# A change to a kernel

A Trainium2 kernel in Tile for eight cores. Each change is traced through the code before it is run; then its result is given, and at the end why.

## The reference

~~~python
import jax, jax.numpy as jnp
from jax import lax
import numpy as np
D_MODEL = 1024
BATCH = 1
SEQ = 256
DEPTH = 2
CONV_CH = 512
CONV_K = 3
GLA_HEADS = 4
GLA_DK = 64
GLA_DV = 128
GLA_KW = GLA_HEADS * GLA_DK
GLA_VW = GLA_HEADS * GLA_DV
GLA_RANK = 16
GLA_TAU = 16.0
GLA_CHUNK = 64
N_BRANCH = 2
IN_SIZES = (CONV_CH, CONV_CH, CONV_CH, GLA_KW, GLA_KW, GLA_VW, GLA_VW, GLA_RANK, D_MODEL, D_MODEL)
IN_COLS = 3 * CONV_CH + 2 * GLA_KW + 2 * GLA_VW + GLA_RANK + 2 * D_MODEL
D_FF = 2816
N_EXPERTS = 8
TOP_K = 2
D_FF_EXPERT = 3584
N_DENSE = (DEPTH + 1) // 2
N_MOE = DEPTH // 2
EPS = 1e-6
kernel_name = "hybrid_conv_gla_moe_block"
def rmsnorm(x, g):
    xf = x.astype(jnp.float32)
    y = xf * lax.rsqrt(jnp.mean(xf * xf, axis=-1, keepdims=True) + EPS)
    return (y * g.astype(jnp.float32)).astype(x.dtype)
def short_conv(u, w):
    c = u.shape[-1]
    return lax.conv_general_dilated(u, w.astype(u.dtype)[:, None, :], window_strides=(1,),
                                    padding=[(CONV_K - 1, 0)],
                                    dimension_numbers=("NWC", "WIO", "NWC"),
                                    feature_group_count=c)
def gla(q, k, v, log_a):
    bn, t, h, dk = q.shape
    dv = v.shape[-1]
    L = GLA_CHUNK
    n = t // L
    def to_chunks(z):
        return z.astype(jnp.float32).reshape(bn, n, L, h, z.shape[-1]).transpose(1, 0, 3, 2, 4)
    qc, kc, vc, gc = (to_chunks(z) for z in (q * (dk ** -0.5), k, v, log_a))
    causal = jnp.tril(jnp.ones((L, L), dtype=bool))
    def step(S, inp):
        q_, k_, v_, g_ = inp
        b = jnp.cumsum(g_, axis=-2)
        o_inter = jnp.einsum("bhlk,bhkv->bhlv", q_ * jnp.exp(b), S)
        diff = b[:, :, :, None, :] - b[:, :, None, :, :]
        decay = jnp.exp(jnp.where(causal[:, :, None], diff, -jnp.inf))
        scores = jnp.einsum("bhik,bhjk,bhijk->bhij", q_, k_, decay)
        o = o_inter + jnp.einsum("bhij,bhjv->bhiv", scores, v_)
        b_last = b[:, :, -1:, :]
        S = jnp.exp(b_last[:, :, 0, :])[..., None] * S + jnp.einsum(
            "bhjk,bhjv->bhkv", k_ * jnp.exp(b_last - b), v_)
        return S, o
    S0 = jnp.zeros((bn, h, dk, dv), jnp.float32)
    _, o = lax.scan(step, S0, (qc, kc, vc, gc))
    return o.transpose(1, 0, 3, 2, 4).reshape(bn, t, h, dv)
def token_mixer(hn, w_in, w_a2, b_a, conv_w, gla_norm_g, w_branch, w_out):
    bn, t, _ = hn.shape
    p = hn @ w_in
    idx, acc = [], 0
    for s in IN_SIZES[:-1]:
        acc += s
        idx.append(acc)
    xc, gb_c, gc_c, q, k, v, g_out, a_low, gate_a, gate_b = jnp.split(p, idx, axis=-1)
    y_a = gb_c * short_conv(gc_c * xc, conv_w)
    log_a = jax.nn.log_sigmoid((a_low @ w_a2 + b_a).astype(jnp.float32)) / GLA_TAU
    o = gla(q.reshape(bn, t, GLA_HEADS, GLA_DK), k.reshape(bn, t, GLA_HEADS, GLA_DK),
            v.reshape(bn, t, GLA_HEADS, GLA_DV), log_a.reshape(bn, t, GLA_HEADS, GLA_DK))
    o = rmsnorm(o, gla_norm_g).astype(hn.dtype).reshape(bn, t, GLA_VW)
    y_b = o * jax.nn.silu(g_out)
    ya_d = y_a @ w_branch[0]
    yb_d = y_b @ w_branch[1]
    merged = jax.nn.sigmoid(gate_a) * ya_d + jax.nn.sigmoid(gate_b) * yb_d
    return merged @ w_out
def swiglu(h, w_gate, w_up, w_down):
    return (jax.nn.silu(h @ w_gate) * (h @ w_up)) @ w_down
def moe(h, w_router, w_gate, w_up, w_down):
    logits = (h @ w_router).astype(jnp.float32)
    top_l, top_i = lax.top_k(logits, TOP_K)
    top_w = jax.nn.softmax(top_l, axis=-1)
    gates = jnp.sum(jax.nn.one_hot(top_i, N_EXPERTS, dtype=jnp.float32) * top_w[..., None],
                    axis=-2).astype(h.dtype)
    y = jnp.zeros_like(h)
    for e in range(N_EXPERTS):
        y = y + gates[..., e:e + 1] * swiglu(h, w_gate[e], w_up[e], w_down[e])
    return y
def setup_float32(seed: int = 0) -> dict:
    key = jax.random.key(0)
    ks = jax.random.split(key, 24)
    f32 = jnp.float32
    def nrm(k, shape, fan_in):
        return jax.random.normal(k, shape, f32) * (fan_in ** -0.5)
    def gain(k, shape):
        return 1.0 + 0.02 * jax.random.normal(k, shape, f32)
    return {
        "x": jax.random.normal(ks[0], (BATCH, SEQ, D_MODEL), f32),
        "ln1_g": gain(ks[1], (DEPTH, D_MODEL)),
        "w_in": nrm(ks[2], (DEPTH, D_MODEL, IN_COLS), D_MODEL),
        "w_a2": nrm(ks[3], (DEPTH, GLA_RANK, GLA_KW), GLA_RANK),
        "b_a": 0.1 * jax.random.normal(ks[4], (DEPTH, GLA_KW), f32),
        "conv_w": nrm(ks[5], (DEPTH, CONV_K, CONV_CH), CONV_K),
        "gla_norm_g": gain(ks[6], (DEPTH, GLA_DV)),
        "w_branch": nrm(ks[7], (DEPTH, N_BRANCH, CONV_CH, D_MODEL), CONV_CH),
        "w_out": nrm(ks[8], (DEPTH, D_MODEL, D_MODEL), D_MODEL),
        "ln2_g": gain(ks[9], (DEPTH, D_MODEL)),
        "ffn_w_gate": nrm(ks[10], (N_DENSE, D_MODEL, D_FF), D_MODEL),
        "ffn_w_up": nrm(ks[11], (N_DENSE, D_MODEL, D_FF), D_MODEL),
        "ffn_w_down": nrm(ks[12], (N_DENSE, D_FF, D_MODEL), D_FF),
        "w_router": nrm(ks[13], (N_MOE, D_MODEL, N_EXPERTS), D_MODEL),
        "moe_w_gate": nrm(ks[14], (N_MOE, N_EXPERTS, D_MODEL, D_FF_EXPERT), D_MODEL),
        "moe_w_up": nrm(ks[15], (N_MOE, N_EXPERTS, D_MODEL, D_FF_EXPERT), D_MODEL),
        "moe_w_down": nrm(ks[16], (N_MOE, N_EXPERTS, D_FF_EXPERT, D_MODEL), D_FF_EXPERT),
        "final_g": gain(ks[17], (D_MODEL,)),
    }
def reference_float32(x, ln1_g, w_in, w_a2, b_a, conv_w, gla_norm_g, w_branch, w_out, ln2_g,
              ffn_w_gate, ffn_w_up, ffn_w_down, w_router, moe_w_gate, moe_w_up, moe_w_down,
              final_g):
    for l in range(DEPTH):
        x = x + token_mixer(rmsnorm(x, ln1_g[l]), w_in[l], w_a2[l], b_a[l], conv_w[l],
                            gla_norm_g[l], w_branch[l], w_out[l])
        h = rmsnorm(x, ln2_g[l])
        j = l // 2
        if l % 2 == 0:
            x = x + swiglu(h, ffn_w_gate[j], ffn_w_up[j], ffn_w_down[j])
        else:
            x = x + moe(h, w_router[j], moe_w_gate[j], moe_w_up[j], moe_w_down[j])
    return rmsnorm(x, final_g)
_drawn_inputs = setup_float32
def setup_float32(seed=0):
    import zlib
    import numpy as np
    out = dict(_drawn_inputs(seed))
    spreads = {}
    factors = {}
    for name, (base, spread) in spreads.items():
        noise = np.random.default_rng([zlib.crc32(name.encode()), seed]).standard_normal(out[name].shape)
        drawn = base * np.exp(spread * noise) if base else spread * noise
        out[name] = __import__('jax').numpy.asarray(drawn.astype(out[name].dtype))
    for name, factor in factors.items():
        out[name] = (out[name] * factor).astype(out[name].dtype)
    return out
def setup_inputs():
    return {k: jnp.asarray(v).astype(jnp.bfloat16) for k, v in setup_float32(0).items()}
def reference(**inputs):
    out = reference_float32(**{k: v.astype(jnp.float32) for k, v in inputs.items()})
    return jax.tree.map(lambda v: v.astype(jnp.bfloat16), out)
~~~

## The kernel

This version passes the check below.

~~~python
import numpy as np
import concourse.bass as bass
from concourse import mybir
BF = mybir.dt.bfloat16
F32 = mybir.dt.float32
I32 = mybir.dt.int32
AF = mybir.ActivationFunctionType
OP = mybir.AluOpType
AX = mybir.AxisListType
GROUP = [list(range(8))]
ALL8 = ("core_a", "core_b", "hbm")
TP4 = ("core_a", "core_b")
EPS = 1e-6
CLAMP = 1e17
LNEXP = "natural_log_exp_and_others"
SILU = "silu_and_others"
QUEUE_US = 3.2
def input_shard_spec():
    return {
        "w_a2": (None, None, TP4),
        "b_a": (None, TP4),
        "conv_w": (None, None, TP4),
        "w_branch": (None, None, None, ALL8),
        "w_out": (None, None, ALL8),
        "ffn_w_gate": (None, None, ALL8),
        "ffn_w_up": (None, None, ALL8),
        "ffn_w_down": (None, ALL8, None),
        "ln2_g": (None, ALL8),
        "w_router": (None, ALL8, None),
        "moe_w_gate": (None, "hbm", None, TP4),
        "moe_w_up": (None, "hbm", None, TP4),
        "moe_w_down": (None, "hbm", TP4, None),
    }
def kernel(tc, ins, outs):
    import ml_dtypes
    nc = tc.nc
    V, S, T, P = nc.vector, nc.scalar, nc.tensor, nc.gpsimd
    bf = ml_dtypes.bfloat16
    pid = nc.partition_id()
    head = pid // 2
    half = pid % 2
    ident_np = np.eye(128, dtype=np.float32)
    tri_np = np.triu(np.ones((128, 128), np.float32))
    m0_np = np.concatenate([tri_np, np.ones((128, 128), np.float32)], 1)
    sel_np = np.zeros((128, 2, 32), np.float32)
    for p in range(128):
        for t in range(2):
            sel_np[p, t, 2 * (p % 16) + t] = 1.0
    cbf_np = np.concatenate(
        [ident_np, m0_np, np.triu(np.ones((128, 128), np.float32), 1),
         sel_np.reshape(128, 64)], 1).astype(bf)
    d_cbf = nc.inline_tensor(cbf_np, name="c_bf")
    NCB = cbf_np.shape[1]
    from contextlib import ExitStack
    es = ExitStack()
    cst = es.enter_context(tc.sbuf_pool(name="cst", bufs=1))
    wexp = es.enter_context(tc.sbuf_pool(name="wexp", bufs=7))
    cb = cst.tile([128, NCB], BF, name="cb")
    pairf = cst.tile([128, 4, 32], F32, name="pairf")
    pairb = cst.tile([128, 32], F32, name="pairb")
    identb = cb[:, 0:128]
    m0 = cb[:, 128:384]
    tri_s = cb[:, 384:512]
    sel = cb[:, 512:576].rearrange("p (t m) -> p t m", t=2)
    onesb = cst.tile([128, 128], BF, name="onesb")
    onesf = cst.tile([128, 128], F32, name="onesf")
    iota = cst.tile([128, 256], BF, name="iota")
    epst = cst.tile([128, 1], F32, name="epst")
    x_loc = cst.tile([128, 256], F32, name="x_loc")
    emat = cst.tile([128, 1024], BF, name="emat")
    fgb = cst.tile([128, 256], BF, name="fgb")
    V.memset(onesb[:], 1.0)
    V.memset(onesf[:], 1.0)
    V.memset(epst[:], EPS)
    NOSYNC = mybir.DependencyInfo(mybir.DependencyClass.NoSync, mybir.DependencyReason.DATA)
    def act_table(name, after):
        p = S.preload_act_table_set(name)
        tc.add_manual_dep(p.ins, after.ins.name, NOSYNC, reason="table switch behind its last user")
        return p
    class Exchange:
        def __init__(self, outs_):
            self.cm = tc.collective(replica_groups=GROUP, shared_outs=outs_, sems=len(outs_))
            self.cc = self.cm.__enter__()
            self.sems = list(self.cc.sems)
        def post(self, dst, src, **kw):
            sem = self.sems.pop(0)
            kw = kw or dict(repeat="R p f -> S p R f")
            return dst, sem, self.cc.remote_dma_broadcast_einops(dst, src, remote_sem=sem, **kw)
        def wait(self, posted):
            dst, sem, inc = posted
            self.cc.wait_inc(sem, inc, acquire=[dst])
        def send(self, dst, src, **kw):
            self.wait(self.post(dst, src, **kw))
        def close(self):
            self.cm.__exit__(None, None, None)
    wg_v = ins["moe_w_gate"][0].rearrange("e (k p) n -> e p k n", p=128)
    wu_v = ins["moe_w_up"][0].rearrange("e (k p) n -> e p k n", p=128)
    wd_v = ins["moe_w_down"][0].rearrange("e (k p) n -> e p k n", p=128)
    fp = ExitStack()
    fw = fp.enter_context(tc.sbuf_pool(name="fw", bufs=1))
    act = fp.enter_context(tc.sbuf_pool(name="act", bufs=1))
    ps = fp.enter_context(tc.psum_pool(name="ps", bufs=8))
    SYNC = mybir.DependencyInfo(mybir.DependencyClass.Sync, mybir.DependencyReason.DATA)
    issued = []
    def D(out, in_, us, limit=QUEUE_US):
        inst = nc.sync.dma_start(out=out, in_=in_).ins
        tot = us
        for prev, pus in reversed(issued):
            if limit is None:
                break
            if tot + pus > limit:
                tc.add_manual_dep(inst, prev.name, SYNC, reason="bounded load queue")
                break
            tot += pus
        issued.append((inst, us))
    def bank():
        return ps.tile([128, 2, 256], F32, name="bk")
    xt = act.tile([128, 2, 1024], BF, name="xt", tag="ag", bufs=4)
    xv = ins["x"][0].rearrange("(t p) d -> p t d", p=128)
    xl = act.tile([128, 2, 128], BF, name="xl")
    wi0 = fw.tile([128, 8, 656], BF, name="wi0")
    wb0 = fw.tile([128, 8, 128], BF, name="wb0")
    wo0 = fw.tile([128, 8, 128], BF, name="wo0")
    wf = fw.tile([128, 8, 704], BF, name="wf")
    wdn = fw.tile([128, 3, 1024], BF, name="wdn")
    wi1 = fw.tile([128, 8, 656], BF, name="wi1")
    wb1 = fw.tile([128, 8, 128], BF, name="wb1")
    wo1 = fw.tile([128, 8, 128], BF, name="wo1")
    wa2 = fw.tile([16, 2, 2, 64], BF, name="wa2")
    wa2r = fw.tile([16, 2, 64], BF, name="wa2r")
    wrb = fw.tile([128, 8], BF, name="wrb")
    veca = fw.tile([8, 128], BF, name="veca")
    vecb = fw.tile([8, 128], BF, name="vecb")
    vba = fw.tile([2, 128], BF, name="vba")
    vecc = fw.tile([3, 128], BF, name="vecc")
    sf = fw.tile([128, 21], F32, name="sf")
    role = fw.tile([128, 3], F32, name="role")
    V.memset(role[:, 0::2], 1.0)
    V.memset(role[:, 1:2], 0.0)
    def win(l):
        return ins["w_in"][l].rearrange("(k p) n -> p k n", p=128)
    P.dma_start(out=veca[0:8, :], in_=ins["ln1_g"][0].rearrange("(k p) -> k p", p=128))
    P.dma_start(out=identb, in_=d_cbf[:, 0:128])
    D(xt[:, 0, :], xv[:, 0, :], 0.8, None)
    D(xt[:, 1, :], xv[:, 1, :], 0.8, None)
    D(wi0[:, :, 640:656], win(0)[:, :, 3072:3088], 0.45, None)
    S.preload_act_table_set(LNEXP)
    for d in range(2):
        P.dma_start(out=vba[:, d * 64:d * 64 + 64], in_=ins["b_a"][:, :])
    P.dma_start(out=wa2r[:], in_=ins["w_a2"].rearrange("l r n -> r l n"))
    P.dma_start(out=vecb[0:6, :], in_=ins["conv_w"].rearrange("l t c -> (l t) c"))
    P.dma_start(out=vecb[6:8, :], in_=ins["gla_norm_g"][:, :])
    P.dma_start(out=cb[:, 128:NCB], in_=d_cbf[:, 128:NCB])
    P.dma_start(out=vecc[0:2, :], in_=ins["ln2_g"][:, :])
    P.dma_start(out=vecc[2:3, :], in_=ins["ln1_g"][1:2, bass.ds(pid * 128, 128)])
    P.dma_start(out=wrb[:], in_=ins["w_router"][0])
    def load_layer(l, wi, wb, wo, lim):
        w = win(l)
        if l == 1:
            D(wi[:, :, 640:656], w[:, :, 3072:3088], 0.45, lim)
        for c in range(2):
            D(wi[:, :, c * 64:c * 64 + 64],
              w[:, :, bass.ds(head * 64 + half * (head * 64 - 512 - 192 * c) + (1536 + 256 * c), 64)], 0.73, lim)
        for dst, off in ((256, head * 128 + half * -2560 + 2560), (128, head * 128 + half * -1536 + 2048)):
            for k in range(0, 8, 4):
                D(wi[:, k:k + 4, dst:dst + 128], w[:, k:k + 4, bass.ds(off, 128)], 0.73, lim)
        for j in range(2):
            for k in range(0, 8, 4):
                D(wi[:, k:k + 4, 384 + 128 * j:512 + 128 * j],
                  w[:, k:k + 4, bass.ds(pid * 128 + 3088 + 1024 * j, 128)], 0.73, lim)
        for r in range(2):
            D(wb[:, r::2, :], ins["w_branch"][l, 1 - r].rearrange("(h i) n -> i h n", i=128), 0.73, lim)
        for k in range(0, 8, 4):
            D(wo[:, k:k + 4, :], ins["w_out"][l].rearrange("(k p) n -> p k n", p=128)[:, k:k + 4, :],
              0.73, lim)
    load_layer(0, wi0, wb0, wo0, None)
    for q in range(4):
        D(fgb[q * 32:(q + 1) * 32, :],
          ins["final_g"][q * 256:(q + 1) * 256].unsqueeze(0).broadcast_to([32, 256]), 0.1)
    dcw = fw.tile([128, 2, 3, 128], BF, name="dcw")
    def conv_diag(l):
        for j in range(3):
            c = sf[:, 8 + 3 * l + j:9 + 3 * l + j]
            if l == 0:
                P.tensor_scalar(dcw[:, l, j, :], identb, c, None, OP.mult)
            else:
                S.mul(dcw[:, l, j, :], identb, c)
    for i, n in enumerate(("ffn_w_gate", "ffn_w_up")):
        for k in range(0, 8, 2):
            D(wf[:, k:k + 2, i * 352:(i + 1) * 352],
              ins[n][0].rearrange("(k p) n -> p k n", p=128)[:, k:k + 2, :], 0.55)
    for q in range(3):
        n = 128 if q < 2 else 96
        for c in range(0, 1024, 512):
            D(wdn[0:n, q, c:c + 512], ins["ffn_w_down"][0, q * 128:q * 128 + n, c:c + 512], 0.43)
    load_layer(1, wi1, wb1, wo1, QUEUE_US)
    g_f, g_m1, g_moe = sf[:, 18:19], sf[:, 20:21], sf[:, 19:20]
    P.iota(iota[:], pattern=[[1, 256]], base=0, channel_multiplier=0,
           allow_small_or_imprecise_dtypes=True)
    wtiles = {}
    def load_w(e, j, pool, lim=QUEUE_US):
        src = (wg_v, wu_v, wd_v)[j][e]
        w = pool.tile([128, 7168], BF, name="w", tag="w")
        w = w[:].rearrange("p (k n) -> p k n", n=src.shape[2])
        for k in range(src.shape[1]):
            D(w[:, k, :], src[:, k, :], 0.75, lim)
        wtiles[e, j] = w
    def rstd_from(ss, n, name, pool):
        l = pool.tile([128, n], F32, name=name + "l")
        r = pool.tile([128, n], F32, name=name + "r")
        S.activation(l[:], ss, AF.Ln, bias=epst[:], scale=1.0 / 1024.0)
        S.activation(r[:], l[:], AF.Exp, scale=-0.5)
        return r
    E = mybir.EngineType
    msched = tc.manual_schedule(engines={E.PE, E.Activation, E.DVE, E.Pool})
    msched.__enter__()
    wm = bank()
    def dummy(n):
        for _ in range(n):
            T.matmul(wm[:, 0, 0:128], lhsT=onesb[:], rhs=onesb[:], start=True, stop=True)
    roleg, rolec = role[:, bass.ds(half, 1)], role[:, bass.ds(half + 1, 1)]
    rs_ = fw.tile([128, 4], F32, name="rs_")
    V.tensor_scalar(rs_[:, 0:1], roleg, 0.125, None, OP.mult)
    V.tensor_scalar(rs_[:, 1:2], roleg, -0.5, None, OP.mult)
    V.tensor_copy(rs_[:, 2:3], rolec)
    V.tensor_copy(rs_[:, 3:4], roleg)
    role_g = rs_[:, 3:4]
    q_scale, n_scale, c_scale = rs_[:, 0:1], rs_[:, 1:2], rs_[:, 2:3]
    dummy(20)
    hT = act.tile([128, 8, 256], BF, name="hT0", tag="ag", bufs=4)
    ss0 = act.tile([128, 2], F32, name="ss0")
    junk = act.tile([128, 1024], BF, name="junk", tag="gs")
    def sumsq(t):
        S.activation(junk[:], xt[:, t, :], AF.Square, accum_out=ss0[:, t:t + 1])
    sumsq(0)
    pts = [[ps.tile([128, 8, 128], BF, name="bk") for _ in range(2)] for _ in range(2)]
    def transposes(t):
        for k in range(8):
            T.transpose(pts[t][k // 4][:, k % 4, :], xt[:, t, k * 128:(k + 1) * 128], identb)
    def scaled(t, b):
        V.tensor_tensor(hT[:, 4 * b:4 * b + 4, t * 128:t * 128 + 128], pts[t][b][:, 0:4, :],
                        sf[:, 4 * b:4 * b + 4].unsqueeze(2).broadcast_to([128, 4, 128]), OP.mult)
    pva = ps.tile([128, 8, 128], BF, name="bk")
    T.transpose(pva[:, 0, 0:8], veca[:], identb[0:8, 0:8])
    transposes(0)
    V.tensor_copy(sf[:, 0:8], pva[:, 0, 0:8])
    scaled(0, 0)
    scaled(0, 1)
    transposes(1)
    sumsq(1)
    for k in range(6, 8):
        S.mul(hT[:, k, 128:256], pts[1][1][:, k - 4, :], sf[:, k:k + 1])
    scaled(1, 0)
    V.tensor_tensor(hT[:, 4:6, 128:256], pts[1][1][:, 0:2, :],
                    sf[:, 4:6].unsqueeze(2).broadcast_to([128, 2, 128]), OP.mult)
    P.tensor_copy(wa2[:], wa2r[:].unsqueeze(2).broadcast_to([16, 2, 2, 64]))
    P.tensor_copy(xl[:], xt[:, :, bass.ds(pid * 128, 128)])
    dummy(10)
    def sigmoid3(out, in_, tmp):
        S.activation(tmp, in_, AF.Exp, scale=-1.0)
        S.activation(tmp, tmp, AF.Ln, bias=1.0)
        S.activation(out, tmp, AF.Exp, scale=-1.0)
    def warm(rhs, n):
        b = bank()
        k = rhs.shape[0]
        for _ in range(n):
            T.matmul(b[:, 0, :], lhsT=onesb[0:k, :], rhs=rhs, start=True, stop=True)
    def norm_begin(ag):
        if ag is None:
            sst = ss0
        else:
            sst = act.tile([128, 2], F32, name="sst")
            V.tensor_reduce(sst[:], ag[1][:].rearrange("p r t -> p t r"), axis=AX.X, op=OP.add)
        l = act.tile([128, 2], F32, name="rnl")
        r = act.tile([128, 2], F32, name="rnr")
        S.activation(l[:], sst[:], AF.Ln, bias=epst[:], scale=1.0 / 1024.0)
        S.activation(r[:], l[:], AF.Exp, scale=-0.5)
        dg = act.tile([128, 2, 128], F32, name="dg")
        V.tensor_tensor(dg[:], identb.unsqueeze(1).broadcast_to([128, 2, 128]),
                        r[:].unsqueeze(2).broadcast_to([128, 2, 128]), OP.mult)
        return l, dg
    def norm_bcast(dg):
        pr = bank()
        T.matmul(pr[:, 0, :], lhsT=onesf[:], rhs=dg[:].rearrange("p a b -> p (a b)"),
                 start=True, stop=True)
        return pr
    def norm_copy(pr):
        R = act.tile([128, 256], F32, name="R")
        S.copy(R[:], pr[:, 0, :])
        return R
    def send_norm(g, ex, ag, ags):
        pay = act.tile([128, 256], BF, name="pay")
        pss_ = act.tile([128, 2], F32, name="pss_")
        sq = act.tile([128, 256], BF, name="sqx")
        S.activation(sq[:], x_loc[:], AF.Square)
        V.tensor_scalar(pay[:], x_loc[:], g, None, OP.mult)
        pss = bank()
        for t in range(2):
            T.matmul(pss[:, 0, t:t + 1], lhsT=sq[:, t * 128:(t + 1) * 128], rhs=onesb[:, 0:1],
                     start=True, stop=True)
        V.tensor_copy(pss_[:], pss[:, 0, 0:2])
        posted = [ex.post(ag[:], pay[:]), ex.post(ags[:].bitcast(I32), pss_[:].bitcast(I32))]
        for q in posted:
            ex.wait(q)
        warm(sq[:], 20)
    def mixer(l, rhs, agn, wi, wb, wo, ex, agY, ag2):
        A = lambda shape, name, dt=F32: act.tile(shape, dt, name=name)
        lo, hi = slice(0, 64), slice(64, 128)
        b32 = lambda ap: ap.rearrange("p (a b) -> p a b", b=32)
        bal, gn = sf[:, 16 + l:17 + l], sf[:, 14 + l:15 + l]
        def proj(out, c0, c1):
            for k in range(8):
                T.matmul(out, lhsT=wi[:, k, c0:c1], rhs=rhs(k), start=(k == 0), stop=(k == 7))
        rl, dg = norm_begin(agn)
        pa = bank()
        proj(pa[0:16, 0, :], 640, 656)
        if l == 0:
            vec_bias()
        al = A([16, 256], "al", BF)
        S.copy(al[:], pa[0:16, 0, :])
        R = norm_copy(norm_bcast(dg))
        pz = bank()
        T.matmul(pz[:, 0, :], lhsT=wa2[:, l].rearrange("p a b -> p (a b)"), rhs=al[:], start=True, stop=True)
        az = A([128, 256], "az")
        tz = A([128, 256], "tz")
        zr = A([128, 256], "zr")
        V.tensor_tensor(zr[:], pz[:, 0, :], R[:], OP.mult)
        if l == 0:
            vec_late()
        pq = bank()
        proj(pq[:, 0, :], 0, 128)
        S.activation(az[:], zr[:], AF.Abs, bias=bal)
        S.activation(az[:], az[:], AF.Exp, scale=-1.0)
        V.tensor_scalar(tz[:], zr[:], bal, 0.0, OP.add, OP.min)
        ks = A([128, 256], "ks")
        S.activation(az[:], az[:], AF.Ln, bias=1.0)
        pd = bank()
        proj(pd[:, 0, :], 256, 384)
        qs = A([128, 4, 32], "qs")
        pq8 = b32(pq[lo, 0, :])
        for h in range(2):
            sl = slice(64 * h, 64 * h + 64)
            V.scalar_tensor_tensor(qs[sl], pq8[:, h::2, :], q_scale[lo], b32(R[lo, :])[:, h::2, :],
                                   OP.mult, OP.mult)
        dd = A([128, 256], "dd")
        S.copy(ks[lo, :], pq[hi, 0, :])
        S.copy(ks[hi, :], pq[hi, 0, :])
        ee = A([128, 256], "ee")
        S.copy(ee[:], pq[:, 0, :])
        pv = bank()
        for t in range(2):
            for k in range(8):
                T.matmul(pv[:, t, 0:128], lhsT=rhs(k)[:, t * 128:(t + 1) * 128],
                         rhs=wi[:, k, 128:256], start=(k == 0), stop=(k == 7))
        if l == 0:
            conv_diag(0)
        rtok2 = A([128, 2], "rtok2")
        u = A([128, 258], "u", BF)
        P.memset(u[:, 0:2], 0.0)
        pe = bank()
        proj(pe[:, 0, :], 128, 256)
        eb = A([128, 256], "eb")
        b16 = A([128, 8, 32], "b16")
        b16f = b16[:].rearrange("p a b -> p (a b)")
        V.tensor_tensor_scan(b16f, tz[:], az[:], 0.0, OP.add, OP.subtract)
        rb = A([128, 4], "rb")
        dq = A([128, 4, 32], "dq")
        for h in range(2):
            sl = slice(64 * h, 64 * h + 64)
            V.tensor_scalar(rb[sl, :], b16[sl, h::2, 15], 1.0 / 16.0, None, OP.mult)
        for h in range(2):
            sl = slice(64 * h, 64 * h + 64)
            V.tensor_tensor(dq[sl], b16[sl, h::2, :],
                            b16[sl, h::2, 15:16].broadcast_to([64, 4, 32]), OP.subtract)
        V.tensor_tensor(dd[:], pd[:, 0, :], R[:], OP.mult)
        P.tensor_tensor(ee[:], ee[:], R[:], OP.mult)
        P.tensor_tensor(u[:, 2:258], dd[:], ee[:], OP.mult)
        st = [bank(), bank()]
        vs = A([128, 2, 128], "vs", BF)
        qp = A([128, 4, 32], "qp", BF)
        kps = []
        for p in range(4):
            n = 128 if p < 2 else 256
            ek = act.tile([128, 256], F32, name="ek", bufs=3)
            S.activation(ek[:, 0:n], b16f[:, 0:n], AF.Exp, scale=-1.0 / 16.0, bias=rb[:, p:p + 1])
            if p == 0:
                S.activation(dq[:], dq[:], AF.Exp, scale=1.0 / 16.0)
            kp = act.tile([128, 256], BF, name="kp", bufs=4)
            V.scalar_tensor_tensor(kp[:, 0:n], ek[:, 0:n], CLAMP, ks[:, 0:n], OP.min, OP.mult)
            kps.append(kp)
            if p == 0:
                V.scalar_tensor_tensor(qp[:], dq[:], CLAMP, qs[:], OP.min, OP.mult)
        S.activation(rtok2[:], rl[:], AF.Exp, scale=-1.0)
        for t in range(2):
            S.mul(vs[:, t, :], pv[:, t, 0:128], rtok2[:, t:t + 1])
        V.scalar_tensor_tensor(eb[:], pe[:, 0, :], c_scale, R[:], OP.mult, OP.mult)
        po = bank()
        for p in range(4):
            if p == 2:
                for j in range(3):
                    T.matmul(po[:, 0, :], lhsT=dcw[:, l, j, :], rhs=u[:, j:j + 256], start=(j == 0), stop=False)
            for h in range(2):
                sl = slice(64 * h, 64 * h + 64)
                T.matmul(st[h][:, 0, p * 32:(p + 1) * 32], lhsT=kps[p][sl, 0:128], rhs=qp[sl, p, :],
                         start=True, stop=True)
                if p >= 2:
                    T.matmul(st[h][:, 1, (p - 2) * 32:(p - 1) * 32], lhsT=kps[p][sl, 128:256],
                             rhs=qp[sl, p, :], start=True, stop=True)
        pg = bank()
        def gate_mm(j, k0, k1):
            for k in range(k0, k1):
                T.matmul(pg[:, j, :], lhsT=wi[:, k, 384 + 128 * j:512 + 128 * j], rhs=rhs(k),
                         start=(k == 0), stop=(k == 7))
        gate_mm(0, 0, 5)
        sg = A([128, 256], "sg")
        S.activation(sg[:], dd[:], AF.Exp, scale=-1.0)
        S.activation(sg[:], sg[:], AF.Ln, bias=1.0)
        s0 = A([128, 8, 32], "s0", BF)
        s1 = A([128, 4, 32], "s1", BF)
        m3 = b32(m0)
        for h in range(2):
            V.tensor_tensor(s0[:, h::2, :], b32(st[h][:, 0, 0:128]), m3[:, h::2, :], OP.mult)
        for h in range(2):
            V.tensor_tensor(s1[:, h::2, :], b32(st[h][:, 1, 0:64]), m3[:, h:4:2, :], OP.mult)
        S.activation(sg[:], sg[:], AF.Exp, scale=-1.0)
        T.matmul(po[:, 0, :], lhsT=vs[:, 0, :], rhs=s0[:].rearrange("p a b -> p (a b)"),
                 start=False, stop=False)
        T.matmul(po[:, 0, 128:256], lhsT=vs[:, 1, :], rhs=s1[:].rearrange("p a b -> p (a b)"),
                 start=False, stop=True)
        gate_mm(0, 5, 8)
        y = A([128, 256], "y", BF)
        osq = A([128, 256], "osq", BF)
        S.activation(osq[:], po[:, 0, :], AF.Square)
        pn = bank()
        T.matmul(pn[:, 0, :], lhsT=onesb[:], rhs=osq[:], start=True, stop=True)
        gate_mm(1, 0, 8)
        V.scalar_tensor_tensor(sg[:], sg[:], gn, dd[:], OP.mult, OP.mult)
        V.tensor_tensor(sg[:], sg[:], eb[:], OP.add)
        V.tensor_tensor(sg[:], po[:, 0, :], sg[:], OP.mult)
        ln = A([128, 256], "ln")
        S.activation(ln[:], pn[:, 0, :], AF.Ln, bias=epst[:], scale=1.0 / 128.0)
        S.activation(ln[:], ln[:], AF.Exp, scale=n_scale)
        V.tensor_tensor(y[:], sg[:], ln[:], OP.mult)
        ex.send(agY[:], y[:])
        if l == 0:
            conv_diag(1)
            later_small()
        gt = A([128, 2, 256], "gt")
        gs = act.tile([128, 2, 256], F32, name="gs", tag="gs")
        for j in range(2):
            V.tensor_tensor(gs[:, j], pg[:, j], R[:], OP.mult)
            sigmoid3(gt[:, j], gs[:, j], gs[:, j])
        if l == 0:
            pt = ps.tile([128, 8, 128], BF, name="bk")
            for t in range(2):
                T.transpose(pt[:, t, :], xl[:, t, :], identb)
            V.tensor_copy(x_loc[:], pt[:, 0:2, :].rearrange("p a b -> p (a b)"))
            vec_later()
        warm(s0[:].rearrange("p a b -> p (a b)"), 18)
        pyb = bank()
        pya = bank()
        for r, py in ((0, pyb), (1, pya)):
            for c in range(r, 8, 2):
                T.matmul(py[:, 0, :], lhsT=wb[:, c, :], rhs=agY[:, c, :], start=(c == r), stop=(c == 6 + r))
        ma = A([128, 256], "ma")
        mb = A([128, 256], "mb")
        V.tensor_tensor(mb[:], pyb[:, 0, :], gt[:, 1, :], OP.mult)
        V.tensor_tensor(ma[:], pya[:, 0, :], gt[:, 0, :], OP.mult)
        mg = A([128, 256], "mg", BF)
        V.tensor_tensor(mg[:], ma[:], mb[:], OP.add)
        ex.send(ag2[:], mg[:])
        warm(mg[:], 16)
        px = bank()
        for c in range(8):
            T.matmul(px[:, 0, :], lhsT=wo[:, c, :], rhs=ag2[:, c, :], start=(c == 0), stop=(c == 7))
        V.tensor_tensor(x_loc[:], px[:, 0, :], x_loc[:], OP.add)
    def vec_bias():
        T.transpose(pva[:, 1, 0:2], vba[:], identb[0:2, 0:2])
        V.tensor_copy(sf[:, 16:18], pva[:, 1, 0:2])
    def vec_late():
        pvb = ps.tile([128, 8, 128], BF, name="bk")
        T.transpose(pvb[:, 0, 0:8], vecb[:], identb[0:8, 0:8])
        V.tensor_scalar(sf[:, 8:14], pvb[:, 0, 0:6], c_scale, None, OP.mult)
        V.tensor_scalar(sf[:, 14:16], pvb[:, 0, 6:8], role_g, None, OP.mult)
    def vec_later():
        pvc = ps.tile([128, 8, 128], BF, name="bk")
        T.transpose(pvc[:, 0, 0:3], vecc[:], identb[0:3, 0:3])
        V.tensor_copy(sf[:, 18:21], pvc[:, 0, 0:3])
    def later_small():
        P.memset(emat[:], 0.0)
        P.tensor_copy(emat[:, bass.ds(pid * 128, 128)], identb)
        V.tensor_reduce(pairb[:], identb.rearrange("p (j m) -> p m j", m=32), axis=AX.X, op=OP.add)
        V.tensor_scalar(pairf[:], pairb[:].unsqueeze(1).broadcast_to([128, 4, 32]), 1.0 / 1024.0, None,
                        OP.mult)
    def agbuf():
        return act.tile([128, 8, 256], BF, name="ag", tag="ag", bufs=4)
    agY, ag2, agN = agbuf(), agbuf(), agbuf()
    agsN = act.tile([128, 8, 2], F32, name="ags")
    ex = Exchange([agY[:], ag2[:], agN[:], agsN[:].bitcast(I32)])
    mixer(0, lambda k: hT[:, k, :], None, wi0, wb0, wo0, ex, agY, ag2)
    send_norm(g_f, ex, agN, agsN)
    ex.close()
    ag = (agN, agsN)
    for i in range(7):
        load_w(i // 3, i % 3, wexp)
    fas = [act.tile([128, 256], BF, name=f"fa{q}", tag=("y", "mg", "fa")[q]) for q in range(3)]
    NQ = (128, 128, 96)
    agf, fpart, agN = agbuf(), agbuf(), agbuf()
    agsN = act.tile([128, 8, 2], F32, name="ags2")
    ex = Exchange([agf[:], agN[:], agsN[:].bitcast(I32)])
    _, dg = norm_begin(ag)
    pfs = []
    R = None
    PIECES = ((0, slice(0, 256)), (1, slice(0, 256)), (2, slice(0, 128)), (2, slice(128, 256)))
    for q, tok in PIECES:
        n = NQ[q]
        if tok.start == 0:
            pfs.append(bank())
        for gu in range(2):
            o = gu * 352 + q * 128
            for k in range(8):
                T.matmul(pfs[q][0:n, gu, tok], lhsT=wf[:, k, o:o + n], rhs=ag[0][:, k, tok],
                         start=(k == 0), stop=(k == 7))
        if R is None:
            R = norm_copy(norm_bcast(dg))
    frs = []
    def ffn_tail(i):
        (q, tok), (fr, fs) = PIECES[i], frs[i]
        V.tensor_tensor(fas[q][0:NQ[q], tok], fr[0:NQ[q], 1, tok], fs[0:NQ[q], tok], OP.mult)
    for i, (q, tok) in enumerate(PIECES):
        n, w = NQ[q], tok.stop - tok.start
        fr = act.tile([128, 2, 256], F32, name="fr", tag=("gs", "gt")[i % 2])
        fs = act.tile([128, 256], F32, name="fs", tag=("ma", "mb")[i % 2])
        for gu in range(2):
            V.tensor_tensor(fr[0:n, gu, tok], pfs[q][0:n, gu, tok], R[0:n, tok], OP.mult)
        sigmoid3(fs[0:n, tok], fr[0:n, 0, tok], fs[0:n, tok])
        V.tensor_tensor(fr[0:n, 1, tok], fr[0:n, 0, tok], fr[0:n, 1, tok], OP.mult)
        frs.append((fr, fs))
        if i:
            ffn_tail(i - 1)
    ffn_tail(3)
    pds = [bank() for _ in range(8)]
    for q, tok in PIECES:
        n = NQ[q]
        for d in range(8):
            T.matmul(pds[d][:, 0, tok], lhsT=wdn[0:n, q, d * 128:(d + 1) * 128], rhs=fas[q][0:n, tok],
                     start=(q == 0), stop=(q == 2), skip_group_check=True)
    for d in range(8):
        (S.copy if d % 2 else V.tensor_copy)(fpart[:, d, :], pds[d][:, 0, :])
    ex.send(agf[:], fpart[:], rearrange="R p S f -> S p R f")
    warm(fas[2][0:96], 20)
    px = bank()
    for c in range(8):
        T.matmul(px[:, 0, :], lhsT=identb, rhs=agf[:, c, :], start=(c == 0), stop=(c == 7))
    V.tensor_tensor(x_loc[:], px[:, 0, :], x_loc[:], OP.add)
    send_norm(g_m1, ex, agN, agsN)
    ex.close()
    agY, ag2 = agbuf(), agbuf()
    ag5 = cst.tile([128, 8, 292], BF, name="ag5")
    ex = Exchange([agY[:], ag2[:], ag5[:].bitcast(I32)])
    mixer(1, lambda k: agN[:, k, :], (agN, agsN), wi1, wb1, wo1, ex, agY, ag2)
    pay = cst.tile([128, 292], BF, name="pay5")
    xgb = act.tile([128, 256], BF, name="xgb", tag="y")
    xgl = act.tile([128, 256], BF, name="xgl", tag="mg")
    sq = act.tile([128, 256], BF, name="sqx")
    xhi = cst.tile([128, 256], BF, name="xhi")
    xlo = cst.tile([128, 256], BF, name="xlo")
    S.activation(sq[:], x_loc[:], AF.Square)
    V.tensor_scalar(xgb[:], x_loc[:], g_moe, None, OP.mult)
    V.scalar_tensor_tensor(xgl[:], x_loc[:], g_moe, xgb[:], OP.mult, OP.subtract)
    p5 = bank()
    p6 = ps.tile([128, 8, 128], BF, name="bk")
    for t in range(2):
        T.transpose(p6[:, t, :], xgb[:, t * 128:(t + 1) * 128], identb)
    S.copy(pay[:, 0:256], p6[:, 0:2, :].rearrange("p a b -> p (a b)"))
    for t in range(2):
        ts = slice(t * 128, (t + 1) * 128)
        T.matmul(p5[:, 0, t * 9:t * 9 + 1], lhsT=sq[:, ts], rhs=onesb[:, 0:1], start=True, stop=True)
    for t in range(2):
        ts = slice(t * 128, (t + 1) * 128)
        for first, xx in ((True, xgb), (False, xgl)):
            T.matmul(p5[:, 0, t * 9 + 1:t * 9 + 9], lhsT=xx[:, ts], rhs=wrb[:], start=first, stop=not first)
    V.tensor_copy(pay[:, 256:292].bitcast(F32), p5[:, 0, 0:18])
    ex.send(ag5[:].bitcast(I32), pay[:].bitcast(I32))
    ex.close()
    V.tensor_copy(xhi[:], x_loc[:])
    V.tensor_tensor(xlo[:], x_loc[:], xhi[:], OP.subtract)
    fp.close()
    mp = ExitStack()
    W2 = mp.enter_context(tc.sbuf_pool(name="w2", bufs=3, reuse_waits="tile"))
    for i in range(7, 10):
        load_w(i // 3, i % 3, W2)
    M = mp.enter_context(tc.sbuf_pool(name="moe", bufs=1, reuse_waits="tile"))
    pm = mp.enter_context(tc.psum_pool(name="pm", bufs=1))
    yt = M.tile([128, 8, 256], BF, name="yt")
    sls = [M.tile([128, 256], F32, name=f"sl{i}") for i in range(2)]
    for i in range(2):
        P.memset(sls[i][:], 0.0)
    P.memset(yt[:], 0.0)
    acc = [[pm.tile([128, 512], F32, name=f"acc{t}{n}") for n in range(2)] for t in range(2)]
    gub = [pm.tile([128, 2, 256], F32, name=f"gu{i}") for i in range(2)]
    yb = [pm.tile([128, 2, 256], F32, name=f"yb{i}") for i in range(2)]
    for q in gub + yb:
        V.memset(q[:], 0.0)
    rot = [gub[0], gub[1], yb[0], yb[1]]
    rot_i = [0]
    def nxt():
        rot_i[0] += 1
        return rot[rot_i[0] % 4]
    for first, part_ in ((True, xhi), (False, xlo)):
        for t in range(2):
            for n in range(2):
                T.matmul(acc[t][n][:], lhsT=part_[:, t::2], rhs=emat[:, n * 512:(n + 1) * 512],
                         start=first, stop=False, skip_group_check=True)
    def warm5(n):
        for _ in range(n):
            T.matmul(yb[1][:, 0, :], lhsT=onesb[:], rhs=xhi[:], start=True, stop=True)
    warm5(14)
    lt = M.tile([128, 2, 9], F32, name="lt")
    V.tensor_reduce(lt[:].rearrange("p t j -> p (t j)"),
                    ag5[:, :, 256:292].bitcast(F32).rearrange("p r j -> p j r"), axis=AX.X, op=OP.add)
    lg = lt[:, :, 1:9]
    srt = M.tile([128, 2, 8], F32, name="srt")
    mk = M.tile([128, 2, 8], BF, name="mk")
    for t in range(2):
        V.max(srt[:, t, :], lg[:, t, :])
    V.tensor_tensor(mk[:], lg, srt[:, :, 1:2].broadcast_to([128, 2, 8]), OP.is_ge)
    rl = M.tile([128, 2], F32, name="rl")
    rs5 = M.tile([128, 2], F32, name="rs5")
    S.activation(rl[:], lt[:, :, 0], AF.Ln, bias=epst[:], scale=1.0 / 1024.0)
    S.activation(rs5[:], rl[:], AF.Exp, scale=-0.5)
    nm1 = M.tile([128, 2], F32, name="nm1")
    V.scalar_tensor_tensor(nm1[:], srt[:, :, 0], -1.0, rs5[:], OP.mult, OP.mult)
    pc = gub[0]
    T.matmul(pc[:, 0, 0:8], lhsT=tri_s, rhs=mk[:, 0, :], start=True, stop=True)
    T.matmul(pc[:, 0, 8:16], lhsT=tri_s, rhs=mk[:, 1, :], start=True, stop=False)
    T.matmul(pc[:, 0, 8:16], lhsT=onesb[:], rhs=mk[:, 0, :], start=False, stop=True)
    T.matmul(pc[:, 0, 16:24], lhsT=onesb[:], rhs=mk[:, 0, :], start=True, stop=False)
    T.matmul(pc[:, 0, 16:24], lhsT=onesb[:], rhs=mk[:, 1, :], start=False, stop=True)
    ex = M.tile([128, 2, 8], F32, name="ex")
    for t in range(2):
        lastexp = S.activation(ex[:, t, :], lg[:, t, :], AF.Exp, bias=nm1[:, t:t + 1], scale=rs5[:, t:t + 1])
    act_table(SILU, lastexp)
    cnt = M.tile([128, 24], I32, name="cnt")
    ovf = M.tile([128, 8], F32, name="ovf")
    pos2 = M.tile([128, 2, 8], F32, name="pos2")
    posg = M.tile([128, 2, 4], F32, name="posg")
    pe_ = M.tile([128, 4, 2, 256], BF, name="pe_")
    pgt = M.tile([128, 4, 2, 256], BF, name="pgt")
    gsl = M.tile([128, 4, 2, 256], BF, name="gsl")
    def onehot(eng, dst, e, scale):
        for t in range(2):
            eng.tensor_scalar(dst[:, e, t, :], iota[:], posg[:, t, e:e + 1], scale(t), OP.is_equal, OP.mult)
    V.tensor_scalar(cnt[:, 0:8], pc[:, 0, 16:24], 1.0, None, OP.max)
    V.scalar_tensor_tensor(pos2[:].rearrange("p t e -> p (t e)"), pc[:, 0, 0:16], 1.0,
                           mk[:].rearrange("p t e -> p (t e)"), OP.add, OP.mult)
    V.tensor_scalar(posg[:], pos2[:, :, bass.ds(half * 4, 4)], -1.0, None, OP.add)
    onehot(V, pe_, 0, lambda t: rs5[:, t:t + 1])
    onehot(P, pe_, 1, lambda t: rs5[:, t:t + 1])
    V.tensor_scalar(ovf[:], pc[:, 0, 16:24], 128.5, None, OP.is_gt)
    V.tensor_scalar(cnt[:, 8:16], ovf[:], 127.0, 1.0, OP.mult, OP.add)
    V.tensor_scalar(cnt[:, 16:24], ovf[:], 511.0, 1.0, OP.mult, OP.add)
    def shapes(i, top):
        regs = [T.alloc_register(f"cn{i}_{j}") for j in range(4)]
        T.reg_load(regs, cnt[0:1, bass.ds(half * 4 + 8 * i, 4)])
        vals = [T.snap(r, min_val=1, max_val=top) for r in regs]
        sr = [T.shape_register(4 * i + j) for j in range(4)]
        T.move_shape(sr, [((1, r),) for r in vals])
        return sr
    srn = shapes(0, 256)
    warm5(6)
    def widths(eng, nm):
        regs = [eng.alloc_register(f"w{nm}{j}") for j in range(4)]
        eng.reg_load(regs, cnt[0:1, bass.ds(half * 4, 4)])
        vals = [eng.snap(r, min_val=1, max_val=256) for r in regs]
        one = [eng.shape_register(j) for j in range(4)]
        two = [eng.shape_register(4 + j) for j in range(4)]
        eng.move_shape(one, [((1, r),) for r in vals])
        eng.move_shape(two, [((256, 2), (1, r)) for r in vals])
        return one, two
    swn, swn2 = widths(S, "s")
    vwn, vwn2 = widths(V, "v")
    def evac2(j, e, dst, src):
        if j % 2 == 0:
            S.activation(dst.shape_from_register(swn2[e]), src.shape_from_register(swn2[e]), AF.Copy)
        else:
            V.tensor_copy(dst.shape_from_register(vwn2[e]), src.shape_from_register(vwn2[e]))
    hxs = {}
    def gather_tokens(e):
        hx = M.tile([128, 8, 256], BF, name="he", tag="b4", bufs=4)
        for k2 in range(4):
            pb = nxt()
            for kk in range(2):
                for t in range(2):
                    r = k2 * 2 + kk
                    T.matmul(pb[:, kk, :].shape_from_register(srn[e]),
                             lhsT=ag5[:, r, t * 128:(t + 1) * 128],
                             rhs=pe_[:, e, t, :].shape_from_register(srn[e]),
                             start=(t == 0), stop=(t == 1))
            evac2(k2, e, hx[:, k2 * 2:k2 * 2 + 2, :], pb[:])
        hxs[e] = hx
    gather_tokens(0)
    sro = shapes(1, 128)
    src = shapes(2, 512)
    exm = M.tile([128, 2, 8], F32, name="exm")
    den = M.tile([128, 2], F32, name="den")
    rden = M.tile([128, 2], F32, name="rden")
    gte = M.tile([128, 2, 4], F32, name="gte")
    V.tensor_tensor(exm[:], ex[:], mk[:], OP.mult)
    V.tensor_reduce(den[:], exm[:], axis=AX.X, op=OP.add)
    V.reciprocal(rden[:], den[:])
    V.tensor_tensor(gte[:], exm[:, :, bass.ds(half * 4, 4)],
                    rden[:].unsqueeze(2).broadcast_to([128, 2, 4]), OP.mult)
    onehot(P, pgt, 0, lambda t: gte[:, t, 0:1])
    acs, ysbs = {}, {}
    def gate_up(e, m):
        if m == 0:
            acs[e] = M.tile([128, 7, 256], BF, name="ac", bufs=2)
        pb = nxt()
        for i in range(2):
            for k in range(8):
                T.matmul(pb[:, i, :].shape_from_register(srn[e]),
                         lhsT=wtiles[e, i][:, k, m * 128:(m + 1) * 128],
                         rhs=hxs[e][:, k, :].shape_from_register(srn[e]),
                         start=(k == 0), stop=(k == 7))
        sl_ = sls[m % 2]
        a = S.activation(sl_[:].shape_from_register(swn[e]), pb[:, 0, :].shape_from_register(swn[e]), AF.Silu)
        V.tensor_tensor(acs[e][:, m, :], pb[:, 1, :], sl_[:], OP.mult)
        return a
    def slots(e):
        tbv = nxt()[:].rearrange("p a b -> p (a b)").bitcast(BF)
        for ov in range(2):
            for t in range(2):
                T.transpose(tbv[:, ov * 256 + t * 128:ov * 256 + (t + 1) * 128],
                            pgt[:, e, t, ov * 128:(ov + 1) * 128], identb)
        V.tensor_copy(gsl[:, e].rearrange("p a b -> p (a b)"), tbv[:, 0:512])
    yts = {}
    def down(e):
        wd = wtiles[e, 2]
        yts[e] = yt
        for j in range(4):
            pb = nxt()
            for i in range(2):
                d = 2 * j + i
                for m in range(7):
                    T.matmul(pb[:, i, :].shape_from_register(srn[e]), lhsT=wd[:, m, d * 128:(d + 1) * 128],
                             rhs=acs[e][:, m, :].shape_from_register(srn[e]), start=(m == 0), stop=(m == 6))
            evac2(j, e, yt[:, 2 * j:2 * j + 2, :], pb[:])
    def to_slots(e, n):
        pb = nxt()[:].rearrange("p a b -> p (a b)")
        for d in range(4):
            T.matmul(pb[:, d * 128:(d + 1) * 128].shape_from_register(sro[e]),
                     lhsT=yts[e][:, n * 4 + d, 128:256], rhs=identb.shape_from_register(sro[e]),
                     start=True, stop=True)
        pbh = nxt()[:].rearrange("p a b -> p (a b)").bitcast(BF)
        for d in range(4):
            T.transpose(pbh[:, d * 128:(d + 1) * 128], yts[e][:, n * 4 + d, 0:128], identb)
        y1 = M.tile([128, 512], BF, name=f"y1{n}")
        y0 = M.tile([128, 512], BF, name=f"y0{n}")
        V.tensor_copy(y0[:], pbh[:, 0:512])
        S.copy(y1[:], pb)
        ysbs[e, 0, n], ysbs[e, 1, n] = y0, y1
    def combine(e, n):
        for t in range(2):
            T.matmul(acc[t][n][:], lhsT=gsl[:, e, 0, t::2], rhs=ysbs[e, 0, n][:],
                     start=False, stop=False, skip_group_check=True)
        for t in range(2):
            T.matmul(acc[t][n][:].shape_from_register(src[e]), lhsT=gsl[:, e, 1, t::2],
                     rhs=ysbs[e, 1, n][:].shape_from_register(src[e]),
                     start=False, stop=(e == 3), skip_group_check=True)
    for e in range(4):
        for m in range(7):
            lastsilu = gate_up(e, m)
            if e and 1 <= m < 5:
                (to_slots if m < 3 else combine)(e - 1, (m - 1) % 2)
        if e == 0:
            load_w(3, 1, wexp)
            load_w(3, 2, wexp)
        if e == 3:
            act_table(LNEXP, lastsilu)
        slots(e)
        if e < 3:
            gather_tokens(e + 1)
            onehot(P, pgt, e + 1, lambda t: gte[:, t, e + 1:e + 2])
        if e < 2:
            onehot(P, pe_, e + 2, lambda t: rs5[:, t:t + 1])
        down(e)
    agx = M.tile([128, 2, 2, 512], BF, name="agx", tag="b4", bufs=4)
    part = M.tile([128, 2, 2, 512], BF, name="part", tag="b4", bufs=4)
    ago = M.tile([128, 8, 256], BF, name="ago", tag="b4", bufs=4)
    ex = Exchange([agx[:, 0], agx[:, 1], ago[0:64], ago[64:128]])
    for n in range(2):
        to_slots(3, n)
    posted = []
    for n in range(2):
        combine(3, n)
        S.copy(part[:, n, 0, :], acc[0][n][:])
        V.tensor_copy(part[:, n, 1, :], acc[1][n][:])
        posted.append(ex.post(agx[:, n], part[:, n], rearrange="R (S i) t n -> S (R i) t n", sizes={"i": 16}))
    for q in posted:
        ex.wait(q)
    pfin = gub[0]
    for q in range(4):
        for t in range(2):
            T.matmul(pfin[q * 32:(q + 1) * 32, 0, :], lhsT=sel[:, t, :],
                     rhs=agx[:, q // 2, t, (q % 2) * 256:(q % 2) * 256 + 256], start=(t == 0), stop=(t == 1))
    fj = M.tile([128, 256], F32, name="fj")
    fss = M.tile([128, 1], F32, name="fss")
    S.activation(fj[:], pfin[:, 0, :], AF.Square, accum_out=fss[:])
    pss = gub[1]
    T.matmul(pss[:, 0, 0:1], lhsT=pairf[:].rearrange("p a b -> p (a b)"), rhs=fss[:], start=True, stop=True)
    fl = M.tile([128, 1], F32, name="fl")
    S.activation(fl[:], pss[:, 0, 0:1], AF.Ln, bias=epst[:])
    S.activation(fl[:], fl[:], AF.Exp, scale=-0.5)
    fo = M.tile([128, 256], BF, name="fo")
    V.scalar_tensor_tensor(fo[:], pfin[:, 0, :], fl[:], fgb[:], OP.mult, OP.mult)
    for q in [ex.post(ago[h], fo[h]) for h in (slice(0, 64), slice(64, 128))]:
        ex.wait(q)
    ex.close()
    ov_ = outs[0][0].rearrange("(r m) (q f) -> q m r f", r=8, q=4)
    for q in range(4):
        (nc.sync if q % 2 == 0 else S).dma_start(out=ov_[q], in_=ago[q * 32:(q + 1) * 32])
    msched.__exit__(None, None, None)
    mp.close()
    es.close()
~~~

## The check

Each version is built for the chip and then run in the instruction-level simulator with its race detector on. The run must end, and the outputs must be finite and agree with the reference within bounds. A version can fail by a data race, a semaphore race, a deadlock, NaN or inf, wrong values, a read of memory that it has not written, or a refusal by the build. The simulator fills memory that was never written with NaN and refuses most reads of bytes that still belong to an earlier tile. Tile gives a tile its slot at its first write; tiles of one tag take their slots in the order in which the code first writes them, while other ready work may be reordered; a deadlock over slots is found when the kernel is built.

## Change 1, to the kernel above

~~~diff
--- before.py
+++ after.py
@@ -678,28 +678,33 @@
         eng.move_shape(one, [((1, r),) for r in vals])
         eng.move_shape(two, [((256, 2), (1, r)) for r in vals])
         return one, two
+    vwn, vwn2 = widths(V, "v")
     swn, swn2 = widths(S, "s")
-    vwn, vwn2 = widths(V, "v")
     def evac2(j, e, dst, src):
         if j % 2 == 0:
             S.activation(dst.shape_from_register(swn2[e]), src.shape_from_register(swn2[e]), AF.Copy)
         else:
             V.tensor_copy(dst.shape_from_register(vwn2[e]), src.shape_from_register(vwn2[e]))
     hxs = {}
-    def gather_tokens(e):
-        hx = M.tile([128, 8, 256], BF, name="he", tag="b4", bufs=4)
-        for k2 in range(4):
-            pb = nxt()
-            for kk in range(2):
-                for t in range(2):
-                    r = k2 * 2 + kk
-                    T.matmul(pb[:, kk, :].shape_from_register(srn[e]),
-                             lhsT=ag5[:, r, t * 128:(t + 1) * 128],
-                             rhs=pe_[:, e, t, :].shape_from_register(srn[e]),
-                             start=(t == 0), stop=(t == 1))
-            evac2(k2, e, hx[:, k2 * 2:k2 * 2 + 2, :], pb[:])
-        hxs[e] = hx
-    gather_tokens(0)
+    def gather_tokens(e, k2):
+        if k2 == 0:
+            hxs[e] = M.tile([128, 8, 256], BF, name="he", tag="b4", bufs=4)
+        pb = nxt()
+        for kk in range(2):
+            for t in range(2):
+                r = k2 * 2 + kk
+                T.matmul(pb[:, kk, :].shape_from_register(srn[e]),
+                         lhsT=ag5[:, r, t * 128:(t + 1) * 128],
+                         rhs=pe_[:, e, t, :].shape_from_register(srn[e]),
+                         start=(t == 0), stop=(t == 1))
+        evac2(k2, e, hxs[e][:, k2 * 2:k2 * 2 + 2, :], pb[:])
+    for k2 in range(4):
+        gather_tokens(0, k2)
+    regs = [S.alloc_register(f"wo{j}") for j in range(4)]
+    S.reg_load(regs, cnt[0:1, bass.ds(half * 4 + 8, 4)])
+    vals = [S.snap(r, min_val=1, max_val=128) for r in regs]
+    swo = [S.shape_register(8 + j) for j in range(4)]
+    S.move_shape(swo, [((128, 4), (1, r)) for r in vals])
     sro = shapes(1, 128)
     src = shapes(2, 512)
     exm = M.tile([128, 2, 8], F32, name="exm")
@@ -711,7 +716,10 @@
     V.reciprocal(rden[:], den[:])
     V.tensor_tensor(gte[:], exm[:, :, bass.ds(half * 4, 4)],
                     rden[:].unsqueeze(2).broadcast_to([128, 2, 4]), OP.mult)
-    onehot(P, pgt, 0, lambda t: gte[:, t, 0:1])
+    for e in range(4):
+        onehot(P, pgt, e, lambda t: gte[:, t, e:e + 1])
+        if e < 2:
+            onehot(P, pe_, e + 2, lambda t: rs5[:, t:t + 1])
     acs, ysbs = {}, {}
     def gate_up(e, m):
         if m == 0:
@@ -738,14 +746,22 @@
     def down(e):
         wd = wtiles[e, 2]
         yts[e] = yt
+        pbs = {}
+        def mm(j, i, ms):
+            if j not in pbs:
+                pbs[j] = nxt()
+            d = 2 * j + i
+            for m in ms:
+                T.matmul(pbs[j][:, i, :].shape_from_register(srn[e]), lhsT=wd[:, m, d * 128:(d + 1) * 128],
+                         rhs=acs[e][:, m, :].shape_from_register(srn[e]), start=(m == 0), stop=(m == 6))
+        for j in range(3):
+            mm(j, 0, range(6))
         for j in range(4):
-            pb = nxt()
-            for i in range(2):
-                d = 2 * j + i
-                for m in range(7):
-                    T.matmul(pb[:, i, :].shape_from_register(srn[e]), lhsT=wd[:, m, d * 128:(d + 1) * 128],
-                             rhs=acs[e][:, m, :].shape_from_register(srn[e]), start=(m == 0), stop=(m == 6))
-            evac2(j, e, yt[:, 2 * j:2 * j + 2, :], pb[:])
+            mm(j, 0, range(6, 7) if j < 3 else range(7))
+            mm(j, 1, range(7))
+            evac2(j, e, yt[:, 2 * j:2 * j + 2, :], pbs[j][:])
+            if e == 3 and j == 2:
+                to_slots(3, 0)
     def to_slots(e, n):
         pb = nxt()[:].rearrange("p a b -> p (a b)")
         for d in range(4):
@@ -758,7 +774,8 @@
         y1 = M.tile([128, 512], BF, name=f"y1{n}")
         y0 = M.tile([128, 512], BF, name=f"y0{n}")
         V.tensor_copy(y0[:], pbh[:, 0:512])
-        S.copy(y1[:], pb)
+        S.activation(y1[:].rearrange("p (a b) -> p a b", a=4).shape_from_register(swo[e]),
+                     pb.rearrange("p (a b) -> p a b", a=4).shape_from_register(swo[e]), AF.Copy)
         ysbs[e, 0, n], ysbs[e, 1, n] = y0, y1
     def combine(e, n):
         for t in range(2):
@@ -771,29 +788,29 @@
     for e in range(4):
         for m in range(7):
             lastsilu = gate_up(e, m)
+            if e and m == 0:
+                slots(e - 1)
             if e and 1 <= m < 5:
                 (to_slots if m < 3 else combine)(e - 1, (m - 1) % 2)
+            if e < 3 and 2 <= m < 6:
+                gather_tokens(e + 1, m - 2)
+            if e == 3 and m == 5:
+                slots(3)
         if e == 0:
             load_w(3, 1, wexp)
             load_w(3, 2, wexp)
         if e == 3:
             act_table(LNEXP, lastsilu)
-        slots(e)
-        if e < 3:
-            gather_tokens(e + 1)
-            onehot(P, pgt, e + 1, lambda t: gte[:, t, e + 1:e + 2])
-        if e < 2:
-            onehot(P, pe_, e + 2, lambda t: rs5[:, t:t + 1])
         down(e)
     agx = M.tile([128, 2, 2, 512], BF, name="agx", tag="b4", bufs=4)
     part = M.tile([128, 2, 2, 512], BF, name="part", tag="b4", bufs=4)
     ago = M.tile([128, 8, 256], BF, name="ago", tag="b4", bufs=4)
     ex = Exchange([agx[:, 0], agx[:, 1], ago[0:64], ago[64:128]])
-    for n in range(2):
-        to_slots(3, n)
     posted = []
     for n in range(2):
         combine(3, n)
+        if n == 0:
+            to_slots(3, 1)
         S.copy(part[:, n, 0, :], acc[0][n][:])
         V.tensor_copy(part[:, n, 1, :], acc[1][n][:])
         posted.append(ex.post(agx[:, n], part[:, n], rearrange="R (S i) t n -> S (R i) t n", sizes={"i": 16}))
~~~

### Trace

1. The hunks in the diff's order:
 - `widths(V, "v")` moves ahead of `widths(S, "s")`.
 - `gather_tokens(e)` becomes `gather_tokens(e, k2)`, one `nxt()` bank per call. The `he` tile (tag `b4`) is made at `k2 == 0`.
 - Scalar gains four registers `wo0..3`, loaded from `cnt[0:1, half*4+8 ..]`, and shape registers 8 to 11 with `((128, 4), (1, r))`.
 - The `onehot(P, ...)` calls for `pgt` and `pe_` that stood in the expert loop move ahead of it.
 - `down` opens three groups (j = 0, 1, 2; i = 0; m = 0..5) first, then closes them. At e = 3, j = 2 it calls `to_slots(3, 0)`.
 - `to_slots` evacuates `pb` into `y1` through `swo[e]` instead of in full.
 - In the loop, `slots(e-1)` runs after m = 0, `gather_tokens(e+1, m-2)` at m = 2..5, and `slots(3)` at m = 5 of e = 3. `to_slots(3, 1)` follows `combine(3, 0)`.

2. The `widths` swap. Both calls only read `cnt[:, 0:8]`, written by `V.tensor_scalar(cnt[:, 0:8], ...)` earlier. Each engine fills its own registers, and `evac2` uses `swn2` and `vwn2` only after both exist. This closes.

3. New Scalar registers. The load reads `cnt` columns 8 to 15, written by `V.tensor_scalar(cnt[:, 8:16], ovf[:], 127.0, 1.0, ...)` before it, giving 1 or 128, inside `min_val=1, max_val=128`. `S.shape_register(0..7)` belongs to `widths`; 8 to 11 do not overlap, and Tensor already uses indices 0 to 11 through `shapes(0..2)`. The top-level names `regs` and `vals` shadow nothing, because the helpers use locals.

4. Partial `y1`: can `combine` read bytes that were not written? Without overflow, `sro[e]`, `swo[e]` and `src[e]` give r = 1, 1 and 1. The four matmuls write `pb` columns 0, 128, 256 and 384. The activation reads exactly those (step 128, count 4, inner 1) and writes the same columns of `y1`. `combine` reads `ysbs[e, 1, n][:].shape_from_register(src[e])`, one element: column 0, written. With overflow the values are 128, 128 and 512: all 512 columns are written and 512 are read. `swo` and `sro` load the same `cnt` columns, and `ovf` drives columns 16 to 23 also, so the cases cannot mix. The result is a fresh one-column product against `gsl[:, e, 1]`, zero there when no token has a slot above 127. The old full copy also carried columns that nobody read. Operand check: fp32 PSUM source, bf16 SBUF output, on Scalar, which may read PSUM; Copy is a function that the Trainium skill says every table set contains, so the table in force does not matter.

5. Interrupted groups in `down`. Does a later `start` destroy a half sum? Let the next banks be b0, b1, b2, b3. The first loop puts m = 0..5 of i = 0 in b0, b1 and b2, each with `start` only at m = 0. Then j = 0: m = 6 with `stop=True` closes b0's left half; only then does `mm(0, 1, range(7))` start in b0's right half. The skill's PSUM page says a starting matmul clears bits over its whole 2 KiB bank, not data. At that point the left half is complete, so a cleared bit harms nothing. The starts in b0 do not reach b1 or b2. For j = 1 and j = 2 it is the same. j = 3 takes b3 with `range(7)` for both halves. No other code calls `nxt()` while the three are open, since `slots`, `gather_tokens` and `to_slots` lie outside the loop's first part.

6. The e = 3 insertion: after `evac2` for j = 2, `to_slots(3, 0)` takes b3 and b0. b0 was read out at j = 0, so its rewrite is behind that read by tracked dependence. It reads `yt` chunks 0 to 3, which `evac2` at j = 0 and j = 1 wrote. j = 3 then takes b1, read out at j = 1. `yts[e] = yt` is set at the top of `down`. This holds.

7. Rotation elsewhere. Each `nxt()` user finishes with its bank in the code order before three further calls: `gate_up` reads its `pb` at once, `gather_tokens` evacuates at once, `to_slots` uses two banks and reads both. `gate_up`'s `V.tensor_tensor(acs[e][:, m, :], pb[:, 1, :], sl_[:], ...)` reads 256 columns, beyond the written width. Might new sharing put bf16 pairs there, read as fp32? `slots` and the transposes write 512 bf16, bytes 0 to 1023, which is half 0; half 1 is bytes 1024 to 2047 and holds only zeros from the memset or finite fp32 sums. The surplus columns of `acs` are not read, since `down` uses `srn[e]`. Harmless.

8. Slot reuse and order. `manual_schedule` covers the four engines, so no slot may wait for a release that stands later on the same engine; code order that contains every needed release earlier meets this.
 - `he`: four tiles, four `b4` slots; he1 first written at e = 0, m = 2, he3 at e = 2, m = 2. `agx`, `part` and `ago` follow with he0 to he2 long read.
 - `y0`/`y1` per n: `to_slots(3, 0)` in `down(3)` comes after `combine(2, 0)` at m = 3; `to_slots(3, 1)` after `combine(2, 1)` at m = 4.
 - `ac` with two buffers: acs[2] is first written after `down(0)`.
 - `wexp`: loads of (3, 1) and (3, 2) still follow the readers of the first two tiles, all in e = 0's gate loop.
 No wait points at a later instruction.

9. Producers before consumers. e = 1: after m = 0 `slots(0)` fills `gsl[:, 0]`; m = 1, 2 run `to_slots(0, 0)` and `(0, 1)`; m = 3, 4 run the combines. `down(1)` overwrites `yt` only afterwards. e = 2 repeats this. e = 3: `slots(2)` at m = 0, `slots(3)` at m = 5, before `combine(3, 0)`. Gather calls at m = 2..5 give k2 = 0..3, all eight chunks of `hxs[e+1]` before `gate_up(e+1, 0)`. `pe_[:, 2]` and `pe_[:, 3]` come from the hoisted loop; `pgt` reads `gte`, written just above. The lambdas are called at once, so `e` is not late-bound.

10. Tail: `combine(3, 0)` finishes `acc[*][0]`, `to_slots(3, 1)` uses rotating banks, then `part[:, 0]` is copied and posted. `combine(3, 1)` comes next with both `ysbs[3, *, 1]` present. The Exchange's buffers are untouched by the moved work.

11. Forecast: no place fails. The riskiest new access is the partly written `y1`, closed by `src[e]`, which reads one column exactly when `swo[e]` writes one per block. Residual risk lies in builder limits for the extra Scalar shape registers. A pass is expected.

Verdict before the run: it passes the check (chance of passing: 89 in 100).

### Result

The version passed the check.

## Why change 1 passed

A near version gave wrong values:

~~~text
AssertionError: relative error 1.342959e-01 > 2e-2
assert 0.13429594921703 < 0.02
~~~

From that version to this one:

~~~diff
--- before.py
+++ after.py
@@ -748,17 +748,16 @@
         yts[e] = yt
         pbs = {}
-        def mm(j, ms):
+        def mm(j, i, ms):
             if j not in pbs:
                 pbs[j] = nxt()
-            for i in range(2):
-                d = 2 * j + i
-                for m in ms:
-                    T.matmul(pbs[j][:, i, :].shape_from_register(srn[e]), lhsT=wd[:, m, d * 128:(d + 1) * 128],
-                             rhs=acs[e][:, m, :].shape_from_register(srn[e]), start=(m == 0), stop=(m == 6),
-                             skip_group_check=True)
-        for j in range(2):
-            mm(j, range(6))
+            d = 2 * j + i
+            for m in ms:
+                T.matmul(pbs[j][:, i, :].shape_from_register(srn[e]), lhsT=wd[:, m, d * 128:(d + 1) * 128],
+                         rhs=acs[e][:, m, :].shape_from_register(srn[e]), start=(m == 0), stop=(m == 6))
+        for j in range(3):
+            mm(j, 0, range(6))
         for j in range(4):
-            mm(j, range(6, 7) if j < 2 else range(7))
+            mm(j, 0, range(6, 7) if j < 3 else range(7))
+            mm(j, 1, range(7))
             evac2(j, e, yt[:, 2 * j:2 * j + 2, :], pbs[j][:])
             if e == 3 and j == 2:
~~~

The place most exposed is the new order inside `down`, where a bank's first group stays open while other groups start. The skill's PSUM page gives the deciding rule: a starting matmul clears the written bits of its whole 2 KiB bank in the quadrants it writes, so a half-finished group there overwrites at its next matmul instead of adding.

Each `pbs[j]` is one bank of two halves. In this version `for j in range(3): mm(j, 0, range(6))` opens only the left half of three different banks. Then `mm(j, 0, range(6, 7) if j < 3 else range(7))` adds m = 6 and closes it, and only afterwards does `mm(j, 1, range(7))` start the right half. No start ever meets an open group in its own bank.

The near version's `mm(j, ms)` looped `for i in range(2)` inside, so with `range(6)` the i = 1 start cleared the bits of the open i = 0 group. Its m = 6 matmul then replaced the sum of m = 0..5 in the left half of banks j = 0 and 1, for d = 0 and 2. That matches the message, relative error 1.342959e-01, finite and wrong. `skip_group_check=True` stood on those matmuls; that it hid a group check is likely, not run.

On a chip. No chip run of this version is shown, and a pass in the simulator leaves that open.

The trace in hindsight. The forecast was right, and step 5 decided it, with the cause the near version confirms: the left half is closed before the right half starts. Step 5's "No other code calls `nxt()` while the three are open" is true: at e = 3 all three are closed before j = 2's `to_slots(3, 0)`. Its "j = 3 takes b3" holds only for e = 0 to 2; at e = 3 it is b1, as step 6 says. Step 7's "finishes with its bank in the code order before three further calls" is true, but its list leaves out `down`: there b0 is read after two further calls, those for b1 and b2, and b2 is evacuated before b3 is taken. The pass settles step 11's doubt over the extra Scalar shape registers.

To carry over. When matmul groups are split or interleaved, list for each PSUM bank which groups are open at every `start=True`; a start in one half of a bank spoils an unfinished group in the other half in the quadrants it writes.
